# A change to a kernel

A Trainium2 kernel in raw Bass. Each change is traced through the code before it is run; then its result is given, and at the end why.

## The inputs

From the reference program:

~~~python
D_MODEL = 1024
BATCH = 1
SEQ = 512
DEPTH = 1
GRID_W = 64
CTX_LEN = 256
N_MIXERS = 4
EPS = 1e-6
N_MOD = 6
FNET_GROUPS = 4
FNET_GROUP_DIM = D_MODEL // FNET_GROUPS
NA_HEADS = 16
NA_HEAD_DIM = D_MODEL // NA_HEADS
NA_WIN_ROWS = 8
NA_WIN_COLS = 16
SG_CHUNK = 128
SG_GROUPS = 4
SG_DIM = D_MODEL
SG_GROUP_DIM = SG_DIM // SG_GROUPS
ATT_HEADS = 16
ATT_KV_HEADS = 4
ATT_GROUP = ATT_HEADS // ATT_KV_HEADS
ATT_HEAD_DIM = D_MODEL // ATT_HEADS
ATT_Q_BLOCK = 128
ROPE_THETA = 10000.0
FFN_DIM = 2816
FFN_CONV = 3
MIX_WIDTH = D_MODEL
RWKV_WIDTH = MIX_WIDTH // 2
POOL_WIDTH = MIX_WIDTH - RWKV_WIDTH
HEAD_SIZE = 64
N_HEADS = RWKV_WIDTH // HEAD_SIZE
D_DECAY_LORA = max(32, int(round(1.8 * RWKV_WIDTH ** 0.5 / 32)) * 32)
D_AAA_LORA = max(32, int(round(1.8 * RWKV_WIDTH ** 0.5 / 32)) * 32)
D_GATE_LORA = max(32, int(round(0.6 * RWKV_WIDTH ** 0.8 / 32)) * 32)
POOL_WINDOWS = (2, 4, 8, 16)
N_POOL_GROUPS = len(POOL_WINDOWS)
RWKV_COLS = sum(SPLIT_SIZES[:6])
def setup_inputs(seed=0):
    out = dict(first_inputs(seed))
    for name, value in second_inputs(seed + 1).items():
        if name != "x":
            out[name + "_2"] = value
    return out
def setup_inputs(seed=0):
    import zlib
    import numpy as np
    out = dict(_drawn_inputs(seed))
    spreads = {}
    factors = {'b_mod': 4.217,
     'g_norm_mix': 8.0,
     'g_norm_ffn': 7.515,
     'b_ffn_conv': 38.191,
     'w_lora_up_2': 7.835,
     'a0_2': 4.908,
     'ln_b_2': 8.0,
     'k_k_2': 3.08}
    for name, (base, spread) in spreads.items():
        noise = np.random.default_rng([zlib.crc32(name.encode()), seed]).standard_normal(out[name].shape)
        drawn = base * np.exp(spread * noise) if base else spread * noise
        out[name] = jnp.asarray(drawn.astype(out[name].dtype))
    for name, factor in factors.items():
        out[name] = (out[name] * factor).astype(out[name].dtype)
    return out
~~~

## The kernel

This version passes the check below. Parts that the changes do not touch are left out, as marked.

~~~python
from contextlib import ExitStack
import numpy as np
import concourse.bass as bass
from concourse import mybir
P = 128
T = 512
D = 1024
KT = D // P
F = 2816
FT = F // P
TT_ = T // P
FG = 256
NCOS = T // 2 + 2
NSIN = T // 2
NF = NCOS + NSIN
NY = T
# ... lines 17 to 25 left out
KAPPA = float(np.exp(-0.5))
# ... lines 27 to 39 left out
U_FNET = 1
U_UP0 = U_FNET + KT
# ... lines 42 to 49 left out
RING = 4
# ... lines 51 to 65 left out
                  ("pool_scale", len(WINDOWS)), ("g_ffn2", KT), ("g_mid", KT), ("g_last", KT), ("eps", 1), ("gn_eps", 1)):
    VEC[_name] = NVEC
    NVEC += _n
NCONST = 3 * P + len(WINDOWS) * PADW
NMASK = 2 * P
# ... lines 71 to 78 stand in the diff
    return STATS.index(which) + 1
def wm_places():
    last, turns, res = {}, {}, []
    for i in range(6 * KT):
        if i < 2 * KT:
# ... lines 84 to 89 left out
        flag = n if n < 15 else n - 12
        turns[flag] = turns.get(flag, 0) + 1
        res.append((n, flag, turns[flag], last.get(n)))
        last[n] = i
# ... lines 94 to 96 left out
        self.bank, self.AA, self.MBR, self.MK, self.BT, self.KT, self.VT = bank, AA, MBR, MK, BT, KT, VT
        self.GH, self.MT, self.TT, self.X, self.S, self.RP, self.OV = GH, MT, TT, X, S, RP, OV
# ... lines 99 to 106 left out
def cleared_through(name):
    return CLEARS.index(name) + 1
# ... lines 109 to 111 left out
def at(steps, pair, name):
    return pair // 2 * len(steps) + steps.index(name) + 1
# ... lines 114 to 134 left out
def build(nc, a_vec, a_const, a_mask, a_x, a_xt, a_cs, a_wmod, a_w, a_lora, a_pool, out):
# ... lines 136 to 138 left out
    MUL, ADD, SUB, MAX = ALU.mult, ALU.add, ALU.subtract, ALU.max
    with ExitStack() as ctx:
# ... lines 141 to 157 left out
        act_hi = view("act_hi", [P, KT, T], o_act, f32r)
        act_lo = view("act_lo", [P, KT, T], o_act + 4 * KT * T, f32r)
# ... lines 160 to 170 left out
        mods = fresh("mods", [P, 6 * KT])
# ... lines 172 to 175 left out
        c_silu, gain, sh_dc = small[:, 0:8], small[:, 8:16], small[:, 16:24]
        x_ss, gain2, one_minus_ka, g_both = small[:, 24:28], small[:, 28:36], small[:, 36:40], small[:, 40:48]
        y_dc, g_mid2 = small[:, 48:56], small[:, 56:64]
        def v(name, i=0, n=1):
            return vec[:, VEC[name] + i:VEC[name] + i + n]
# ... lines 181 to 192 stand in the diff
        mid_sq = view("mid_sq", [P, T], o_hid + 4 * KT * T)
        wm_ring = view("wm_ring", [P, 3, D], o_misc)
        wm_early = view("wm_early", [P, 4, D], o_x)
        wm_mid = view("wm_mid", [P, 6, D], o_hid + 4 * FT * T)
        wm_mid2 = view("wm_mid2", [P, 2, D], o_hid + 4 * TT_ * D)
# ... lines 198 to 201 left out
        junk = view("junk", [P, D], o_hid + 4 * FT * T + 4 * TT_ * (D + NY))
# ... lines 203 to 251 left out
        ps = ctx.enter_context(nc.psum_tensor("ps", [P, 8, T], f32))
        sems = {}
        def sem(name):
            if name not in sems:
                sems[name] = ctx.enter_context(nc.semaphore(name))
            return sems[name]
        raw_full = [sem(f"raw_full{i}") for i in range(RING)]
        wm_full = [sem(f"wm_full{i}") for i in range(15)]
        wm_place = wm_places()
        def wm_buf(n):
            tensor, first = [x for x in ((wm_ring, 0), (wm_early, 3), (wm_mid, 7), (wm_mid2, 13), (wm_late, 15)) if x[1] <= n][-1]
            return tensor[:, n - first, :]
        mod_accs = {SH1: (mod_acc, None), SC1: (mod_acc2, None), GT1: (mod_acc, SH1), SH2: (mod_acc3, None), SC2: (mod_acc, GT1), GT2: (mod_acc3, SH2)}
        def acc_of(vv):
            return mod_accs[vv][0][:, :]
        def running_sum(vv):
            return ps[:, ACC_BANK:ACC_BANK + 2, :].rearrange("p b t -> p (b t)") if vv in (GT1, SH2, SC2) else acc_of(vv)
# ... lines 269 to 283 left out
        def _(sp):
            sp.dma_start(vec[:, :], a_vec).then_inc(sem("loaded_vec"), 16)
            for t in range(TT_):
                sp.dma_start(x_tok[:, t, :], a_x[t * P:(t + 1) * P, :]).then_inc(sem(f"loaded_x{t}"), 16)
                sp.dma_start(cs_raw[:, t, 0:NSIN + 1], a_cs[:, t, 0:NSIN + 1]).then_inc(sem(f"loaded_cs{t}"), 16)
                sp.dma_start(cs_raw[:, t, NSIN + 1:NY], a_cs[:, t, NCOS + 1:NCOS + NSIN]).then_inc(sem(f"loaded_cs{t}"), 16)
            def load_unit(u):
                if u >= RING:
                    sp.wait_ge(lo_done, u - RING + 1)
                sp.dma_start(raw[:, u % RING, :], a_w[u]).then_inc(raw_full[u % RING], 16)
            def load_wm(i):
# ... lines 295 to 301 stand in the diff
                    sp.dma_start(const[:, :], a_const).then_inc(sem("loaded_once"), 16)
                if i == 6:
                    load_unit(0)
            for u in range(1, RING):
                load_unit(u)
            u = RING
            for i in range(2 * KT, 5 * KT):
                if i == 2 * KT + 3:
                    sp.wait_ge(sem("seq_mm"), KT)
                load_wm(i)
                if i == 2 * KT + WM_MID - 1:
                    sp.wait_ge(sem("wm_used"), 2 * KT)
                    sp.dma_start(xT[:, :, :], a_xt).then_inc(sem("loaded_once"), 16)
                for _ in range(UNITS_BEHIND.get(i, 0)):
# ... lines 316 to 318 left out
            def load_through(first, last):
# ... lines 320 to 324 left out
                if turns > 1:
                    with sp.Fori(0, turns) as i:
                        for j in range(RING):
                            sp.wait_ge(lo_done, i * RING + (n + j - RING + 1))
                            sp.dma_start(raw[:, j, :], a_w[bass.ds(i * RING + (n + j), 1)].rearrange("a p n -> p (a n)")).then_inc(raw_full[j], 16)
                    n += turns * RING
# ... lines 331 to 337 stand in the diff
            for i in range(5 * KT + 4, 6 * KT - 1):
                load_wm(i)
            load_through(U_UP0 + 7, U_UP0 + 11)
            load_wm(6 * KT - 1)
            load_through(U_UP0 + 11, U_UP0 + 20)
            sp.wait_ge(sem("mod_mm"), 6)
            sp.dma_start(lora[:, :, :], a_lora[:, 0:2, :]).then_inc(sem("loaded_lora"), 16)
            sp.dma_start(g_lora[:, :], a_lora[:, 2, :]).then_inc(sem("loaded_lora"), 16)
            sp.dma_start(w_pool[:, :, :], a_pool).then_inc(sem("loaded_lora"), 16)
            load_through(U_UP0 + 20, U_IN + 6)
            sp.wait_ge(sem("stat"), turn_of("f1"))
            sp.dma_start(sumsq[:, 0:NMASK], a_mask[:, P:P + NMASK]).then_inc(sem("loaded_masks"), 16)
            load_through(U_IN + 6, NU)
            for h in range(2):
                for m in range(KT):
                    sp.wait_ge(sem("y_out"), h * KT + m + 1)
                    sp.dma_start(out[m * P:(m + 1) * P, h * HALF:(h + 1) * HALF], act_out[:, m, h * HALF:(h + 1) * HALF]).then_inc(sem("stored"), 16)
            sp.wait_ge(sem("stored"), 16 * 2 * KT)
        @block.gpsimd
        def _(pool):
            def low(u, slot):
                pool.wait_ge(hi_done, u + 1)
                for q in range(LOW_PARTS):
                    c = slice(q * D // LOW_PARTS, (q + 1) * D // LOW_PARTS)
                    ins = nc.gpsimd.tensor_tensor(w_lo[:, slot, c], raw[:, slot, c], w_hi[:, slot, c].bitcast(f32), SUB)
# ... lines 363 to 377 left out
            def sum_squares(stage, u):
                s, done = ffn_sems(stage), stage * FT
                for m in range(1, KT - stage):
# ... lines 381 to 383 left out
                    if m > 1:
                        pool.wait_ge(s["nx_sum"], m - 1)
                    nc.gpsimd.tensor_tensor(sumsq[:, :], sq_buf[:, 0, :] if m == 1 else sumsq[:, :], sq_buf[:, m, :], ADD).then_inc(s["nx_sum"], 1)
                if stage == 1:
# ... lines 388 to 395 stand in the diff
                low(u, u % RING)
                for m in range(n_sum, min(n_sum + (2 if u == U_UP0 else 1), X0_POOL + 1)):
                    pool.wait_ge(sem("x0_sq"), m + 1)
                    if m > 1:
                        pool.wait_ge(sem("x0_sum"), m - 1)
                    nc.gpsimd.tensor_tensor(sumsq[:, :], sumsq[:, :], sq_buf[:, m, :], ADD).then_inc(sem("x0_sum"), 1)
# ... lines 402 to 409 left out
            def pooling(g, win):
# ... lines 411 to 415 left out
                pool.wait_ge(sem("in_read"), IN_ORDER.index(("pool", g)) + 1)
                step(nc.gpsimd.tensor_tensor(pool_b[:, PADW:PADW + 1], x[:, 0:1], ones[:, 0:1], MUL))
                step(nc.gpsimd.tensor_tensor(pool_b[:, PADW + 1:], x[:, 1:T], x[:, 0:T - 1], ADD))
                src, k = pool_b, 2
                while k < win:
                    dst = pool_b if src is not pool_b else pool_c
                    step(nc.gpsimd.tensor_tensor(dst[:, PADW:], src[:, PADW:], src[:, PADW - k:PADW + T - k], ADD))
# ... lines 423 to 426 left out
                nc.gpsimd.tensor_tensor(x, src[:, PADW:], x, SUB).then_inc(sem("pooled"), 1)
# ... lines 428 to 452 left out
            def pair(p):
# ... lines 454 to 472 left out
                for e in (0, 2):
                    r = slice(e * SB, (e + 1) * SB)
# ... lines 475 to 505 left out
            for h in range(2):
                x = slice(h * HALF, (h + 1) * HALF)
                for m in range(1, KT - h):
# ... lines 509 to 511 left out
                    nc.gpsimd.tensor_tensor(sumsq[:, x], sq_buf[:, 0, x] if m == 1 else sumsq[:, x], sq_buf[:, m, x], ADD).then_inc(f2["nx_sum"], 1)
        @block.scalar
        def _(act):
            def after(s, n):
                act.wait_ge(s, n)
            def high(u, slot, turn, first=False):
# ... lines 518 to 520 left out
                nc.scalar.activation(w_hi[:, slot, :], raw[:, slot, :], ACT.Copy).then_inc(hi_done, 1)
            def high_n(u):
                if u < NU:
                    high(u, u % RING, u // RING, u < RING)
            n_chain = [0]
            def chain(ins):
                n_chain[0] += 1
                ins.then_inc(a_chain, 1)
                act.wait_ge(a_chain, n_chain[0])
# ... lines 530 to 532 left out
            for t in range(TT_):
                after(sem(f"loaded_x{t}"), 16)
                chain(nc.scalar.activation(junk[:, :], x_tok[:, t, :], ACT.Square, accum_out=x_ss[:, t:t + 1]))
                nc.scalar.activation(x_ss[:, t:t + 1], x_ss[:, t:t + 1], ACT.Sqrt, bias=v("eps"), scale=1.0 / D).then_inc(sem("x_sd"), 1)
                nc.scalar.activation(xn_hi[:, t * D:(t + 1) * D], x_tok[:, t, :], ACT.Copy).then_inc(sem("in_hi"), 1)
                after(sem(f"loaded_cs{t}"), 32)
                after(sem("x_rstd"), t + 1)
# ... lines 540 to 576 stand in the diff
                after(s_new, m + 1)
                if ready is not None:
                    after(*ready)
                nc.scalar.activation(dst, xT[:, m, :], ACT.Square).then_inc(s_sq, 1)
            def x0_square(m):
                squares(sem("x0_new"), sem("x0_sq"), m, sumsq[:, :] if m == 0 else sq_buf[:, m, :])
            for m in range(KT):
                high_n(U_FNET + m + AHEAD)
# ... lines 585 to 591 left out
            high_n(U_UP0 + AHEAD)
# ... lines 593 to 595 left out
            nc.scalar.activation(x0_wide[:, :, :], norms[:, 0, 0:TT_].unsqueeze(2).to_broadcast([P, TT_, P]), ACT.Copy).then_inc(sem("y_wide"), 1)
            for m in range(KT):
                after(sem("t_new"), m + 1)
                nc.scalar.activation(act_hi[:, m, :], t_buf[:, m % 2, :], ACT.Identity, bias=mod(SH2, m)).then_inc(sem("a_hi"), 1)
            def ffn(stage, u_up, u_dn):
                s, done = ffn_sems(stage), stage * FT
                def up_pair(i, first):
                    for q in range(2):
# ... lines 604 to 608 left out
                        if stage == 0:
                            act.wait_ge(unit_used, u_up + 2 * j + 1)
                            if not first:
                                act.wait_ge(s["hid_lo"], j + (done - 1))
                            nc.scalar.activation(g_buf[:, q, :], ps[:, 2 * q, :], ACT.Identity, bias=b_conv(j), scale=tap(1, j)).then_inc(s["c1"], 1)
                        act.wait_ge(s["act_in"], j + (done + 1))
                        nc.scalar.activation(g_buf[:, q, :], g_buf[:, q, :], ACT.Silu).then_inc(s["silu"], 1)
                        act.wait_ge(s["hid"], j + (done + 1))
                        nc.scalar.activation(hid_hi[:, bass.ds(j * T, T)], g_buf[:, q, :], ACT.Copy).then_inc(s["hid_hi"], 1)
# ... lines 618 to 620 left out
                for kt in range(FT - LAST_KT + RING - AHEAD):
                    high_n(u_dn + kt + AHEAD)
# ... lines 623 to 626 left out
            def next_input(s, m, g):
                if m == KT - 1:
                    high_n(U_IN + 1)
                after(s["x_new"], m + 1)
                nc.scalar.activation(act_hi[:, m, :], xT[:, m, :], ACT.Copy, scale=v(g, m)).then_inc(s["nx_hi"], 1)
                nc.scalar.activation(sq_buf[:, m, :], xT[:, m, :], ACT.Square).then_inc(s["nx_sq"], 1)
                if m == KT - 1:
                    high_n(U_IN + AHEAD - 1)
            after(sem("wm_used"), 5 * KT)
# ... lines 636 to 638 left out
            for m in range(KT):
                if m == KT - 1:
                    high_n(U_UP1 + 1)
                after(s0["x_new"], m + 1)
                nc.scalar.activation(act_hi[:, m, :], xT[:, m, :], ACT.Copy, scale=g_both[:, m:m + 1]).then_inc(s0["nx_hi"], 1)
                nc.scalar.activation(sq_buf[:, m, :], xT[:, m, :], ACT.Square).then_inc(s0["nx_sq"], 1)
                if m == KT - 1:
                    high_n(U_UP1 + AHEAD - 1)
# ... lines 647 to 655 left out
            def own_share(name, p, dst):
                i = IN_SHIFTED.index((name, p))
                after(sem("in_read"), IN_ORDER.index((name, p)) + 1)
# ... lines 659 to 662 left out
                nc.scalar.activation(dst, pads[:, i % 2, 1:T + 1], ACT.Copy, scale=one_minus_mu[:, i:i + 1]).then_inc(sem("in_part"), 1)
            def in_new(name, p=0):
                after(sem("in_new"), IN_SHIFTED.index((name, p)) + 1)
# ... lines 666 to 673 left out
            def exponentials(p):
                after(sem("cs_ready"), p + 1)
                chain(nc.scalar.activation(pchunk[:, p, :], rR[:, p, CH - 1:T:CH], ACT.Exp, scale=-KAPPA))
# ... lines 677 to 685 left out
            def widen(p):
                after(sem("nr_inv"), 1)
                nc.scalar.activation(sq[p].rearrange("q (s k) -> q s k", k=HS), norms[:, p, :].unsqueeze(2).to_broadcast([P, NSYS, HS]), ACT.Copy).then_inc(sem("nr_wide"), 1)
            def gate_out(p):
                after(sem("g_mm"), p + 1)
                nc.scalar.activation(rG[:, p, :], ps[:, 6 + p % 2, :], ACT.Copy).then_inc(sem("g_read"), 1)
            def tri_out(pp):
                after(sem("tri_mm"), 2 * pp + 2)
                src = ps[:, 4 + 2 * pp:6 + 2 * pp, :].rearrange("q h (n t) -> q h n t", t=CH)
                dst = slice(pp * 2 * NSYS, (pp + 1) * 2 * NSYS)
                if pp == 0:
                    for e in range(4):
                        r = slice(e * SB, (e + 1) * SB)
                        ins = nc.scalar.activation(tri_g[r, dst, :].rearrange("q (h n) t -> q h n t", h=2), src[r, :, :, e % 2 * SB:(e % 2 + 1) * SB], ACT.Copy)
# ... lines 700 to 753 left out
            def pair(p):
# ... lines 755 to 772 left out
                did("AVa", nc.scalar.activation(b.AA[:, 0:2, :, HS:P], ps[:, b.bank + 2, 0:HALF].rearrange("q (c h k) -> q c h k", c=2, h=2), ACT.Copy))
# ... lines 774 to 778 left out
                for e in range(4):
                    r = slice(e * SB, (e + 1) * SB)
                    ins = nc.scalar.activation(b.TT[r, :, e * SB:(e + 1) * SB].rearrange("q (h c) t -> q h c t", h=2), systems_of(tri_t, p)[r], ACT.Copy)
# ... lines 782 to 801 left out
                did("wide", nc.scalar.activation(rK[:, p, :].rearrange("q (s k) -> q s k", k=HS), norms[:, p, :].unsqueeze(2).to_broadcast([P, NSYS, HS]), ACT.Copy))
                yield
                yield
            def mix_hi(p):
                nc.scalar.activation(act_hi[:, p, :], rG[:, p, :], ACT.Copy).then_inc(sem("mix_hi"), 1)
            def pool_hi(g):
                after(sem("pool_mm"), g + 1)
                nc.scalar.activation(act_hi[:, PAIRS + g, :], ps[:, g, :], ACT.Copy, scale=v("pool_scale", g)).then_inc(sem("pool_hi"), 1)
            def closing():
                assert U_OUT % RING == 3
                act.wait_ge(tensor_step[1], at(PE_STEPS, PAIRS - 1, "OV"))
                high_n(U_OUT)
# ... lines 814 to 818 left out
                high_n(U_OUT + 1)
# ... lines 820 to 822 left out
                high_n(U_OUT + 2)
# ... lines 824 to 832 left out
                high_n(U_OUT + RING - 1)
# ... lines 834 to 838 left out
            def x2_high(m):
                after(sem("act_free"), m + 1)
                after(sem("x2_new"), m + 1)
                nc.scalar.activation(act_hi[:, m, :], xT[:, m, :], ACT.Copy, scale=v("g_ffn2", m)).then_inc(sem("x2_hi"), 1)
            for m in range(KT - 1):
                if m:
                    high_n(U_OUT + m + AHEAD)
                x2_square(m)
            for m in range(KT):
                if m == 2:
                    high_n(U_OUT + KT - 1 + AHEAD)
# ... lines 850 to 857 left out
            def y_widen(h):
                after(sem("y_inv"), h + 2)
                nc.scalar.activation(y_wide[:, h, :, :], norms[:, h, 0:2].unsqueeze(2).to_broadcast([P, 2, P]), ACT.Copy).then_inc(sem("y_wide"), 1)
            after(s2["silu"], 3 * FT)
            nc.scalar.activation(norms[:, 0, 0:1], v("eps"), ACT.Sqrt)
            for h in range(2):
                x = slice(h * HALF, (h + 1) * HALF)
# ... lines 865 to 873 left out
        def _(ve):
            after = ve.wait_ge
            count = {}
            def chain(ins, name=None):
                s = v_chain if name is None else sem(name)
                count[name] = count.get(name, 0) + 1
                ins.then_inc(s, 1)
                ve.wait_ge(s, count[name])
            def tt(o, a, b, op, name=None):
                chain(nc.vector.tensor_tensor(o, a, b, op), name)
            def stt(o, a, s, b, op0, op1, name=None):
                chain(nc.vector.scalar_tensor_tensor(o, a, s, b, op0, op1), name)
            def tsc(o, a, s1, s2, op0, op1, name=None):
                chain(nc.vector.tensor_scalar(o, a, s1, s2, op0, op1), name)
            def x_inverse(t):
                after(sem("x_sd"), t + 1)
                chain(nc.vector.reciprocal(x_ss[:, t:t + 1], x_ss[:, t:t + 1]), "x_rstd")
            def x_low(t):
                x = slice(t * D, (t + 1) * D)
                after(sem("in_hi"), 2 * t + 1)
                tt(xn_lo[:, x], x_tok[:, t, :], xn_hi[:, x].bitcast(f32), SUB)
            def cs_low(t):
                x = slice(t * NY, (t + 1) * NY)
# ... lines 897 to 915 stand in the diff
            cs_low(0)
            x_inverse(1)
            x_low(1)
            cs_low(1)
            x_inverse(2)
            x_low(2)
            cs_low(2)
            after(sem("c_silu"), 1)
            wm(0)
            x_inverse(3)
# ... lines 926 to 970 stand in the diff
            after(sem("loaded_once"), 2 * 16)
            done = 3 * KT + 2
            def x0_sum(m):
                after(sem("x0_sum"), m - 1)
                after(sem("x0_sq"), m + 1)
                nc.vector.tensor_tensor(sumsq[:, :], sumsq[:, :], sq_buf[:, m, :], ADD).then_inc(sem("x0_sum"), 1)
            for m in range(KT):
                after(unit_used, U_FNET + m + 1)
                stt(xT[:, m, :], ps[:, fnet_bank(m), :], mod(GT1, m), xT[:, m, :], MUL, ADD, "x0_new")
                for i in range(done, done + SUMS_BEHIND[m]):
                    wm(i)
                done += SUMS_BEHIND[m]
                if m == KT - 2:
                    x0_sum(KT - 3)
                    mod_out(SH2)
            assert done == 5 * KT
# ... lines 987 to 990 left out
            def inverse(which, name=None):
                after(sem("sd"), turn_of(which))
                chain(nc.vector.reciprocal(rstd[:, :], rstd[:, :]), name)
            mod_out(SC2)
            stt(gain2, mods[:, SC2 * KT:(SC2 + 1) * KT], 1.0, v("g_ffn", 0, KT), ADD, MUL)
            def a_low(m):
                after(sem("a_hi"), m + 1)
                stt(act_lo[:, m, :], t_buf[:, m % 2, :], mod(SH2, m), act_hi[:, m, :].bitcast(f32), ADD, SUB, "a_lo")
            after(sem("y_bc"), 1)
            for m in range(KT):
                stt(t_buf[:, m % 2, :], xT[:, m, :], gain2[:, m:m + 1], ps[:, 6, :], MUL, MUL, "t_new")
# ... lines 1002 to 1004 left out
            def ffn(stage, u_up):
                s, done = ffn_sems(stage), stage * FT
                def tap(k, j):
                    return vec[:, bass.ds(VEC["conv"] + k * FT + j, 1)]
                def up_pair(i, first):
                    for q in range(2):
                        j = 2 * i + q
                        gate, val, g, u_ = ps[:, 2 * q, :], ps[:, 2 * q + 1, :], g_buf[:, q, :], u_buf[:, q, :]
                        if stage == 0:
                            ve.wait_ge(s["c1"], j + 1)
                            nc.vector.scalar_tensor_tensor(g[:, 1:T], gate[:, 0:T - 1], tap(0, j), g[:, 1:T], MUL, ADD).then_inc(s["c2"], 1)
                            ve.wait_ge(s["c2"], j + 1)
                            nc.vector.scalar_tensor_tensor(g[:, 0:T - 1], gate[:, 1:T], tap(2, j), g[:, 0:T - 1], MUL, ADD).then_inc(s["act_in"], 1)
                            ve.wait_ge(s["silu"], j + (done + 1))
                            ve.wait_ge(unit_used, u_up + 2 * j + 2)
                            nc.vector.tensor_tensor(g, val, g, MUL).then_inc(s["hid"], 1)
                        else:
                            ve.wait_ge(unit_used, u_up + 2 * j + 1)
                            if not first:
                                ve.wait_ge(s["hid_lo"], j + (done - 1))
# ... lines 1025 to 1027 left out
                            ve.wait_ge(s["silu"], j + (done + 1))
                            ve.wait_ge(s["val_read"], j + 1)
                            nc.vector.tensor_tensor(g, g, u_, MUL).then_inc(s["hid"], 1)
                        ve.wait_ge(s["hid_hi"], j + (done + 1))
                        nc.vector.tensor_tensor(hid_lo[:, bass.ds(j * T, T)], g, hid_hi[:, bass.ds(j * T, T)].bitcast(f32), SUB).then_inc(s["hid_lo"], 1)
                if stage == 0:
                    for k in range(KT // 2):
                        wm(GT2 * KT + k)
                up_pair(0, True)
                if stage == 0:
                    for i in range(1, 4):
                        for k in range(KT // 2 + 2 * i - 2, min(KT // 2 + 2 * i, KT)):
                            wm(GT2 * KT + k)
                        up_pair(i, False)
                    mod_out(GT2)
                if stage == 1:
                    ve.wait_ge(sem("sd"), turn_of("f0"))
                    chain(nc.vector.reciprocal(sumsq[:, :], sumsq[:, :]))
                    for m in range(KT):
                        stt(xT[:, m, :], xT[:, m, :], v("g_mid", m), sumsq[:, :], MUL, MUL)
                with ve.Fori(4 if stage == 0 else 1, FT // 2) as i:
                    up_pair(i, False)
                ve.wait_ge(s["hid_lo"], FT + done)
            def next_x(stage, scale, g):
                s, f = ffn_sems(stage), f"f{stage}_"
                gains = g_both if stage == 0 else None if g is None else v(g, 0, KT)
                def low(m):
                    after(s["nx_hi"], m + 1)
                    stt(act_lo[:, m, :], xT[:, m, :], gains[:, m:m + 1], act_hi[:, m, :].bitcast(f32), MUL, SUB, f + "nx_lo")
                def add_square(m):
                    after(s["nx_sq"], m + 1)
                    tt(sumsq[:, :], sumsq[:, :], sq_buf[:, m, :], ADD, f + "nx_sum")
                for m in range(KT):
                    after(s["down_tile"], m + 1)
                    stt(xT[:, m, :], ps[:, m, :], mod(GT2, m) if scale is None else scale, xT[:, m, :], MUL, ADD, f + "x_new")
# ... lines 1063 to 1072 left out
                if stage == 1:
                    after(s["nx_sum"], KT - 2)
                    after(s["nx_sq"], KT)
                    tt(sumsq[:, :], sumsq[:, :], sq_buf[:, KT - 1, :], ADD, f + "sum_all")
                if stage == 0:
                    after(s["nx_sq"], 1)
                    tsc(mid_sq[:, :], sq_buf[:, 0, :], g_mid2[:, 0:1], None, MUL, ALU.bypass)
                    for m in range(1, KT):
                        after(s["nx_sq"], m + 1)
                        stt(mid_sq[:, :], sq_buf[:, m, :], g_mid2[:, m:m + 1], mid_sq[:, :], MUL, ADD, "mid_sum")
                    after(sem("sd"), turn_of("f0"))
                    tsc(rstd[:, :], ps[:, 6, :], EPS / D, EPS * EPS, MUL, ADD)
                    after(sem("stat"), turn_of("mid"))
                    stt(rstd[:, :], ps[:, 7, :], 1.0 / D, rstd[:, :], MUL, ADD, "mid_ms")
                    after(sem("sd"), turn_of("mid"))
                    chain(nc.vector.reciprocal(rstd[:, :], rstd[:, :]))
# ... lines 1089 to 1091 left out
            tt(g_mid2, v("g_mid", 0, KT), v("g_mid", 0, KT), MUL)
            tt(g_both, v("g_mid", 0, KT), v("g_ffn1", 0, KT), MUL, "g_both")
# ... lines 1094 to 1219 left out
            def pair(p):
# ... lines 1221 to 1263 left out
                heads = [(slice(h * HS, (h + 1) * HS)) for h in range(2)]
                for half, k, odd in (("a", 0, 0), ("b", 1, 1)):
                    pe_did(f"MT{half}")
                    after(sem("cleared"), cleared_through(f"MT{p % 2}"))
                    for r in heads:
                        ins = nc.vector.tensor_tensor(b.MT[r, odd:NCH:2, r], bank(k)[r, :].rearrange("q (c t) -> q c t", t=P)[:, :, r],
                                                      ident[r, r].unsqueeze(1).to_broadcast([HS, NCP, HS]), ADD)
# ... lines 1271 to 1273 left out
                for half, k, odd in (("a", 3, 0), ("b", 2, 1)):
                    pe_did(f"N{half}")
                    after(sem("cleared"), cleared_through(f"S{p % 2}"))
                    for r in heads:
                        ins = nc.vector.tensor_tensor(b.S[r, odd:NCH:2, r], bank(k)[r, :].rearrange("q (c t) -> q c t", t=P)[:, :, r],
# ... lines 1279 to 1283 left out
                for c in range(1, NCH - 1):
                    pe_did(f"S{c}")
                    ve_did("Nb")
                    did(f"S{c}", nc.vector.scalar_tensor_tensor(b.S[:, c, :], bank((c + 1) % 2)[:, 0:P], pchunk[:, p, c:c + 1], b.S[:, c, :], MUL, ADD))
# ... lines 1288 to 1291 left out
                chain(nc.vector.tensor_copy(y[:, 0:CH], b.OV[:, 0:CH]))
                did("Y", nc.vector.tensor_tensor(y[:, CH:T], bank(3)[:, CH:T], b.OV[:, CH:T], ADD))
# ... lines 1294 to 1296 left out
                did("yc", nc.vector.scalar_tensor_tensor(y, bank(0), -1.0 / HS, y, MUL, ADD))
# ... lines 1298 to 1305 left out
                stt(y, y, v("ln_b", p), rBonus[:, p, :], ADD, ADD)
                did("out", nc.vector.tensor_tensor(rG[:, p, :], y, rG[:, p, :], MUL))
                yield
            def mix_lo(p):
                after(sem("mix_hi"), p + 1)
                tt(act_lo[:, p, :], rG[:, p, :], act_hi[:, p, :].bitcast(f32), SUB, "mix_lo")
            def pool_lo(g):
                after(sem("pool_hi"), g + 1)
                stt(act_lo[:, PAIRS + g, :], ps[:, g, :], v("pool_scale", g), act_hi[:, PAIRS + g, :].bitcast(f32), MUL, SUB, "pool_lo")
# ... lines 1315 to 1330 left out
            def x2_new(m):
                after(unit_used, U_OUT + m + 1)
                tt(xT[:, m, :], ps[:, m % 4, :], xT[:, m, :], ADD, "x2_new")
            def x2_sum(m):
                after(sem("x2_sq"), m + 1)
                tt(sumsq[:, :], sumsq[:, :], sq_buf[:, m, :], ADD, "x2_sum")
            def x2_low(m):
                after(sem("x2_hi"), m + 1)
                stt(act_lo[:, m, :], xT[:, m, :], v("g_ffn2", m), act_hi[:, m, :].bitcast(f32), MUL, SUB, "x2_lo")
# ... lines 1340 to 1351 left out
            def x_out(h, m):
                x = slice(h * HALF, (h + 1) * HALF)
                after(s2["down_tile"], h * KT + m + 1)
                nc.vector.scalar_tensor_tensor(xT[:, m, x], ps[:, m, x], 0.5, xT[:, m, x], MUL, ADD).then_inc(s2["x_new"], 1)
# ... lines 1356 to 1358 left out
            def y_tile(h, m):
                x = slice(h * HALF, (h + 1) * HALF)
                after(sem("y_bc"), h + 2)
                after(s2["x_new"], h * KT + m + 1)
                nc.vector.scalar_tensor_tensor(act_out[:, m, x], xT[:, m, x], v("g_last", m), ps[:, 1 + h, 0:HALF], MUL, MUL).then_inc(sem("y_out"), 1)
# ... lines 1364 to 1380 left out
        def _(pe):
            after = pe.wait_ge
            def three(o, wh, wl, xh, xl, start, stop, **check):
                nc.tensor.matmul(o, wh, xh, start=start, stop=False, **check)
                nc.tensor.matmul(o, wh, xl, start=False, stop=False, **check)
                return nc.tensor.matmul(o, wl, xh, start=False, stop=stop, **check)
            def blk(slot, b):
# ... lines 1388 to 1396 stand in the diff
            def mod_columns(vv):
                for m in range(KT):
                    mod_column(vv, m)
            def seq(m, k):
                w = slice(k * D + m * P, k * D + (m + 1) * P)
                x = slice(k * NY, (k + 1) * NY)
                last = three(ps[:, seq_bank(m), :], xn_hi[:, w], xn_lo[:, w], cs_hi[:, x], cs_lo[:, x], k == 0, k == TT_ - 1)
                if k == TT_ - 1:
                    last.then_inc(sem("seq_mm"), 1)
            for k in range(TT_):
                after(sem("cs_lo"), k + 1)
                for m in range(KT - 1):
                    seq(m, k)
# ... lines 1410 to 1431 stand in the diff
                    if ready is not None:
                        after(*ready(k))
                    if column_of is not None and k >= KT // 2:
                        mod_column(column_of, 2 * k - KT)
                        mod_column(column_of, 2 * k - KT + 1)
                    last = three(ps[:, bank, :], *blk(slot, k), act_hi[:, k, :], act_lo[:, k, :], k == 0, k == KT - 1)
                    if k == 0 and owed is not None:
                        owed()
# ... lines 1440 to 1446 stand in the diff
                return (sem("f_lo_pool"), k + 1) if k < F_POOL else (sem("f_lo"), k - F_POOL + 1)
            def tile_by_tile(s):
                return lambda k: (s, k + 1)
            MOD_TILES = {3: GT1, 6: SH2}
            for m in range(KT):
                if m >= 5:
                    after(sem("x0_new"), m - 4)
                unit_by_output(U_FNET + m, (U_FNET + m) % RING, fnet_bank(m), f_lows if m == 0 else None, given_back(sem("chan_mm"), 1) if m == 0 else None, MOD_TILES.get(m))
            def stat(s_sum, n, bank=6, sums=sumsq[:, :]):
                after(s_sum, n)
                nc.tensor.matmul(ps[:, bank, :], ones, sums, start=True, stop=True).then_inc(sem("stat"), 1)
            after(sem("x0_sum"), KT - 1)
            for t in range(TT_):
                last = nc.tensor.matmul(ps[:, 2, t:t + 1], sumsq[:, t * P:(t + 1) * P], ones[:, 0:1], start=True, stop=True)
            last.then_inc(sem("y_stat"), 1)
            mod_columns(SC2)
# ... lines 1463 to 1466 left out
            def ffn(stage, u_up, u_dn, ready, mid, owed=None):
                s, done = ffn_sems(stage), stage * FT
                def up_pair(i, first):
                    for q in range(2):
                        j = 2 * i + q
                        for h in range(2):
                            off = u_up + 2 * q + h
                            if not first:
                                if stage == 0:
                                    pe.wait_ge(s["act_in"] if h == 0 else s["hid"], j + (done - 1))
                                else:
                                    pe.wait_ge(s["act_in"] if h == 0 else s["val_read"], j + (done if h == 0 else 0) - 1)
                            entry = first and q == 0 and h == 0
                            unit_by_output(4 * i + off, off % RING, 2 * q + h, ready if entry else None, owed if entry else None)
                        if first and q == 0 and stage > 0:
                            mid()
                def entry_step(n, k):
# ... lines 1484 to 1488 left out
                    last = three(ps[:, n, :], *blk(u % RING, k), act_hi[:, k, :], act_lo[:, k, :], k == 0, k == KT - 1)
# ... lines 1490 to 1508 left out
                def down(kt, u, slot, x, start, stop, signal=True):
                    after(lo_done, u + 1)
                    after(s["hid_lo"], kt + (done + 1))
                    for m in range(KT):
                        last = three(ps[:, m, :], *blk(slot, m), hid_hi[:, x], hid_lo[:, x], start, stop)
                    last.then_inc(unit_used, 1)
                after(lo_done, u_dn + 1)
                for m in (4, 5, 6, 7, 0, 1, 2, 3):
                    if m == 0:
                        after(s["hid"], FT + done)
                    last = three(ps[:, m, :], *blk(u_dn % RING, m), hid_hi[:, 0:T], hid_lo[:, 0:T], True, False)
                last.then_inc(unit_used, 1)
                for kt in range(1, 4):
                    down(kt, u_dn + kt, (u_dn + kt) % RING, slice(kt * T, (kt + 1) * T), False, False)
# ... lines 1523 to 1526 left out
                for kt in range(4 * turns, FT - LAST_KT):
                    down(kt, u_dn + kt, (u_dn + kt) % RING, slice(kt * T, (kt + 1) * T), False, False)
# ... lines 1529 to 1531 left out
                after(s["hid_lo"], FT + done)
                def tile(m, kt):
                    x = slice(kt * T, (kt + 1) * T)
                    return three(ps[:, m, :], *blk((u_dn + kt) % RING, m), hid_hi[:, x], hid_lo[:, x], False, kt == FT - 1)
# ... lines 1536 to 1541 left out
            def part(u, kt, m, h, stop):
                x = slice(kt * T + h * HALF, kt * T + (h + 1) * HALF)
                return three(ps[:, m, h * HALF:(h + 1) * HALF], *blk(u % RING, m), hid_hi[:, x], hid_lo[:, x], False, stop, skip_group_check=h == 1)
# ... lines 1545 to 1583 left out
            ffn(0, U_UP0, U_DN0, tile_by_tile(sem("a_lo")), lambda: mod_columns(GT2))
# ... lines 1585 to 1670 left out
            def pair(p):
# ... lines 1672 to 1720 left out
                def systems(half):
                    c0 = 0 if half == "a" else 2
# ... lines 1723 to 1835 left out
            ffn(2, U_UP2, U_DN2, tile_by_tile(sem("x2_lo")), lambda: stat(sem("x2_sum"), KT - 1), given_back(sem("act_free"), 1))
# ... lines 1837 to 1859 left out
def kernel(**inputs):
# ... lines 1861 to 1877 left out
    units = np.concatenate(
# ... lines 1879 to 1900 left out
~~~

## The check

Each version is built for the chip and then run in the instruction-level simulator with its race detector on. The run must end, and the outputs must be finite and agree with the reference within bounds. A version can fail by a data race, a semaphore race, a deadlock, NaN or inf, wrong values, a read of memory that it has not written, or a refusal by the build. The simulator fills memory that was never written with NaN and refuses most reads of bytes that still belong to an earlier tile.

## Change 1, to the kernel above

~~~diff
--- before.py
+++ after.py
@@ -71,8 +71,13 @@
 def seq_bank(m):
     return m % 7
 ACC_BANK = 4
+DC_BANK = 3
+def high_turn(t):
+    return t + 1 + (t > 1) + (t > 2)
+def chan_bank(t):
+    return (t + 1) % 7
 def fnet_bank(m):
-    return (6, 0, 1, 2, 3)[m % 5]
+    return (2, 3, 6, 0, 1)[m % 5]
 WM_MID = 11
 STATS = ("f0", "mid", "f1", "x2", "f2")
 def turn_of(which):
@@ -181,12 +186,21 @@
         def mod(which, m):
             return mods[:, which * KT + m:which * KT + m + 1]
         SH1, SC1, GT1, SH2, SC2, GT2 = range(6)
+        MOD_ORDER = (SC1, SH1, GT1, SH2, SC2, GT2)
+        def mod_turn(vv):
+            return MOD_ORDER.index(vv) + 1
         x_tok = view("x_tok", [P, TT_, D], o_act)
         cs_raw = view("cs_raw", [P, TT_, NY], o_act + 4 * TT_ * D)
         y_raw = view("y_raw", [P, KT, NY], o_act)
         xn_hi, xn_lo = hid_hi[:, 0:TT_ * D], hid_lo[:, 0:TT_ * D]
         cs_hi, cs_lo = (h[:, TT_ * D:TT_ * (D + NY)] for h in (hid_hi, hid_lo))
         y_hi, y_lo = (h[:, TT_ * (D + NY):TT_ * (D + NY) + KT * NY] for h in (hid_hi, hid_lo))
+        def dc_column(y):
+            return y.rearrange("p (m f) -> p m f", f=NY)[:, :, 0]
+        def dc_tiles(tiles_):
+            return tiles_[:, :, 0].rearrange("p (g m) -> p m g", m=2)
+        def dc_products():
+            return ps[:, DC_BANK, 0:KT].rearrange("p (m g) -> p m g", m=2)
         f_buf = view("f_buf", [P, KT, T], o_hid)
         q_buf = view("q_buf", [P, 4, NSIN], o_hid + 4 * (TT_ * (D + NY) + KT * NY))
         sq_buf = view("sq_buf", [P, KT, T], o_hid)
@@ -295,7 +309,7 @@
                 n, flag, _, before = wm_place[i]
                 if before is not None:
                     sp.wait_ge(sem("wm_used"), before + 1)
-                sp.dma_start(wm_buf(n), a_wmod[i]).then_inc(wm_full[flag], 16)
+                sp.dma_start(wm_buf(n), a_wmod[MOD_ORDER[i // KT] * KT + i % KT]).then_inc(wm_full[flag], 16)
             for i in range(2 * KT):
                 load_wm(i)
                 if i == 3:
@@ -331,7 +345,7 @@
                 while n < last:
                     load_unit(n)
                     n += 1
-            sp.wait_ge(sem("chan_mm"), KT)
+            sp.wait_ge(sem("chan_mm"), KT + 1)
             for i in range(5 * KT, 5 * KT + 4):
                 load_wm(i)
             load_through(u, U_UP0 + 7)
@@ -388,8 +402,8 @@
                     low(u, u % RING)
             low_through(0, U_FNET + 1)
             for t in range(F_POOL):
-                pool.wait_ge(sem("f_hi"), t + 1)
-                nc.gpsimd.tensor_tensor(act_lo[:, t, :], f_buf[:, t, :], act_hi[:, t, :].bitcast(f32), SUB).then_inc(sem("f_lo_pool"), 1)
+                pool.wait_ge(sem("f_hi"), high_turn(t))
+                nc.gpsimd.tensor_tensor(act_lo[:, t, 1:T], f_buf[:, t, 1:T], act_hi[:, t, 1:T].bitcast(f32), SUB).then_inc(sem("f_lo_pool"), 1)
             low_through(U_FNET + 1, U_FNET + AHEAD + SQ_LAG)
             n_sum = 1
             for u in range(U_FNET + AHEAD + SQ_LAG, U_UP0 + AHEAD):
@@ -540,37 +554,44 @@
                 nc.scalar.activation(cs_hi[:, t * NY:(t + 1) * NY], cs_raw[:, t, :], ACT.Copy, scale=x_ss[:, t:t + 1]).then_inc(sem("in_hi"), 1)
             high_n(0)
             after(sem("cs_lo"), TT_)
-            for m in range(KT):
+            def y_out(m):
                 after(sem("seq_mm"), m + 1)
                 nc.scalar.activation(y_raw[:, m, :], ps[:, seq_bank(m), :], ACT.Copy).then_inc(sem("y_raw"), 1)
-            high_n(1)
             def y_high(m):
                 nc.scalar.activation(y_hi[:, m * NY + 1:(m + 1) * NY], y_raw[:, m, 1:NY], ACT.Copy, scale=gain[:, m:m + 1]).then_inc(sem("y_hi"), 1)
             def q_out(t):
                 after(sem("chan_mm"), t + 1)
                 if t >= 4:
                     after(sem("f_new"), t - 3)
-                nc.scalar.activation(q_buf[:, t % 4, :], ps[:, 2 * (t % 3) + 1, 0:NSIN], ACT.Copy).then_inc(sem("q_new"), 1)
+                nc.scalar.activation(q_buf[:, t % 4, :], ps[:, chan_bank(t), NSIN:T], ACT.Copy).then_inc(sem("q_new"), 1)
             def f_high(t):
                 after(sem("f_new"), t + 1)
-                nc.scalar.activation(act_hi[:, t, :], f_buf[:, t, :], ACT.Copy).then_inc(sem("f_hi"), 1)
+                nc.scalar.activation(act_hi[:, t, 1:T], f_buf[:, t, 1:T], ACT.Copy).then_inc(sem("f_hi"), 1)
+            for m in range(KT - 1):
+                y_out(m)
             after(sem("gain_dc"), 1)
             y_high(0)
+            y_high(1)
+            y_out(KT - 1)
+            for m in range(2, KT):
+                y_high(m)
+            high_n(1)
+            for t in range(4):
+                q_out(t)
+            f_high(0)
+            q_out(4)
+            f_high(1)
+            q_out(5)
             after(sem("gain_dc"), 2)
-            nc.scalar.activation(y_hi.rearrange("p (m f) -> p m f", f=NY)[:, :, 0], y_dc, ACT.Copy).then_inc(sem("y_hi"), 1)
-            for m in range(1, 6):
-                y_high(m)
-            q_out(0)
-            q_out(1)
-            y_high(6)
-            y_high(7)
-            q_out(2)
-            for t in range(3, KT):
-                q_out(t)
-                f_high(t - 3)
-                if t == 5:
-                    high_n(2)
-            for t in range(KT - 3, KT):
+            nc.scalar.activation(dc_column(y_hi), y_dc, ACT.Copy).then_inc(sem("f_hi"), 1)
+            f_high(2)
+            q_out(6)
+            after(sem("chan_mm"), KT + 1)
+            nc.scalar.activation(dc_tiles(act_hi), dc_products(), ACT.Copy).then_inc(sem("f_hi"), 1)
+            f_high(3)
+            q_out(7)
+            high_n(2)
+            for t in range(4, KT):
                 f_high(t)
             high_n(3)
             def squares(s_new, s_sq, m, dst, ready=None):
@@ -897,19 +918,19 @@
                 after(sem("in_hi"), 2 * t + 2)
                 stt(cs_lo[:, x], cs_raw[:, t, :], x_ss[:, t:t + 1], cs_hi[:, x].bitcast(f32), MUL, SUB, "cs_lo")
             def wm(i):
-                vv, k = divmod(i, KT)
+                vv, k = MOD_ORDER[i // KT], i % KT
                 n, flag, turn, _ = wm_place[i]
                 run = running_sum(vv)
                 acc = acc_of(vv) if k == KT - 1 else run
                 after(wm_full[flag], 16 * turn)
                 if k == (0 if vv == GT2 else KT - 1) and mod_accs[vv][1] is not None:
-                    after(sem("mod_mm"), mod_accs[vv][1] + 1)
+                    after(sem("mod_mm"), mod_turn(mod_accs[vv][1]))
                 if k == 0:
                     tsc(acc, wm_buf(n), c_silu[:, 0:1], None, MUL, ALU.bypass, "wm_used")
                 else:
                     stt(acc, wm_buf(n), c_silu[:, k:k + 1], run, MUL, ADD, "wm_used")
             def mod_out(vv):
-                after(sem("mod_mm"), vv + 1)
+                after(sem("mod_mm"), mod_turn(vv))
                 tt(mods[:, vv * KT:(vv + 1) * KT], ps[:, 7, vv * KT:(vv + 1) * KT], v("b_mod", vv * KT, KT), ADD, "mod_read")
             x_inverse(0)
             x_low(0)
@@ -926,45 +947,46 @@
             wm(1)
             x_low(3)
             cs_low(3)
-            for i in range(2, 2 * KT):
+            for i in range(2, KT + 3):
                 wm(i)
-                if i == KT + 5:
-                    mod_out(SH1)
-                    tsc(sh_dc, mods[:, SH1 * KT:(SH1 + 1) * KT], float(T), None, MUL, ALU.bypass)
             mod_out(SC1)
             stt(gain, mods[:, SC1 * KT:(SC1 + 1) * KT], 1.0, v("g_mix", 0, KT), ADD, MUL, "gain_dc")
-            after(sem("y_raw"), KT)
+            def y_low(m):
+                after(sem("y_hi"), m + 1)
+                stt(y_lo[:, m * NY + 1:(m + 1) * NY], y_raw[:, m, 1:NY], gain[:, m:m + 1], y_hi[:, m * NY + 1:(m + 1) * NY].bitcast(f32), MUL, SUB, "y_lo")
+            def f_sums(t):
+                after(sem("q_new"), t + 1)
+                f, q, c = f_buf[:, t, :], q_buf[:, t % 4, 1:NSIN], ps[:, chan_bank(t), 0:NSIN]
+                tt(f[:, 1:NSIN], c[:, 0:NSIN - 1], q, SUB)
+                chain(nc.vector.tensor_copy(f[:, NSIN:NSIN + 1], c[:, NSIN - 1:NSIN]))
+                tt(f[:, NSIN + 1:T][:, ::-1], c[:, 0:NSIN - 1], q, ADD, "f_new")
+            def f_low(t):
+                after(sem("f_hi"), high_turn(t))
+                tt(act_lo[:, t, 1:T], f_buf[:, t, 1:T], act_hi[:, t, 1:T].bitcast(f32), SUB, "f_lo")
+            for m in range(KT):
+                y_low(m)
+            f_sums(0)
+            for i in range(KT + 3, 2 * KT):
+                wm(i)
+            f_sums(1)
+            mod_out(SH1)
+            tsc(sh_dc, mods[:, SH1 * KT:(SH1 + 1) * KT], float(T), None, MUL, ALU.bypass)
             tt(y_dc, y_raw[:, :, 0], gain, MUL)
             tt(y_dc, y_dc, sh_dc, ADD, "gain_dc")
-            def y_low(m):
-                after(sem("y_hi"), m + (2 if m else 1))
-                stt(y_lo[:, m * NY + 1:(m + 1) * NY], y_raw[:, m, 1:NY], gain[:, m:m + 1], y_hi[:, m * NY + 1:(m + 1) * NY].bitcast(f32), MUL, SUB, "y_lo")
-            def f_sums(t):
-                b = 2 * (t % 3)
-                after(sem("q_new"), t + 1)
-                f, q = f_buf[:, t, :], q_buf[:, t % 4, 1:NSIN]
-                tt(f[:, 1:NSIN], ps[:, b, 1:NSIN], q, SUB)
-                chain(nc.vector.tensor_copy(f[:, 0:NSIN + 1:NSIN], ps[:, b, 0:NSIN + 1:NSIN]))
-                tt(f[:, NSIN + 1:T][:, ::-1], ps[:, b, 1:NSIN], q, ADD, "f_new")
-            def f_low(t):
-                after(sem("f_hi"), t + 1)
-                tt(act_lo[:, t, :], f_buf[:, t, :], act_hi[:, t, :].bitcast(f32), SUB, "f_lo")
-            y_low(0)
-            after(sem("y_hi"), 2)
-            tt(y_lo.rearrange("p (m f) -> p m f", f=NY)[:, :, 0], y_dc, y_hi.rearrange("p (m f) -> p m f", f=NY)[:, :, 0].bitcast(f32), SUB)
-            for m in range(1, 6):
-                y_low(m)
-            f_sums(0)
-            f_sums(1)
-            y_low(6)
-            y_low(7)
-            for t in range(2, KT):
+            f_sums(2)
+            after(sem("f_hi"), 3)
+            tt(dc_column(y_lo), y_dc, dc_column(y_hi).bitcast(f32), SUB, "y_lo")
+            f_sums(3)
+            f_sums(4)
+            after(sem("f_hi"), 5)
+            tt(dc_tiles(act_lo), dc_products(), dc_tiles(act_hi).bitcast(f32), SUB, "y_lo")
+            for t in range(5, KT):
                 f_sums(t)
             for t in range(F_POOL, KT):
                 f_low(t)
             for i in range(2 * KT, 3 * KT):
                 wm(i)
-            after(sem("chan_mm"), KT)
+            after(sem("chan_mm"), KT + 1)
             for i in range(3 * KT, 3 * KT + 2):
                 wm(i)
             mod_out(GT1)
@@ -1388,9 +1410,9 @@
                 return w_hi[:, slot, b * P:(b + 1) * P], w_lo[:, slot, b * P:(b + 1) * P]
             def mod_column(vv, m):
                 if m == 0:
-                    after(sem("wm_used"), KT * (vv + 1))
-                    if vv:
-                        after(sem("mod_read"), vv)
+                    after(sem("wm_used"), KT * mod_turn(vv))
+                    if mod_turn(vv) > 1:
+                        after(sem("mod_read"), mod_turn(vv) - 1)
                 last = nc.tensor.matmul(ps[:, 7, vv * KT + m:vv * KT + m + 1], acc_of(vv)[:, m * P:(m + 1) * P], ones[:, 0:1], start=True, stop=True)
                 if m == KT - 1:
                     last.then_inc(sem("mod_mm"), 1)
@@ -1410,22 +1432,31 @@
             after(sem("loaded_once"), 16)
             after(sem("y_raw"), 1)
             for k in range(TT_):
+                if k < 2:
+                    for m in range(4 * k, 4 * k + 4):
+                        mod_column(SC1, m)
                 seq(KT - 1, k)
-                mod_column(SH1, 2 * k)
-                mod_column(SH1, 2 * k + 1)
-            mod_columns(SC1)
             after(lo_done, U_DFT + 1)
             for t in range(KT):
                 g, mm = divmod(t, 2)
-                b = 2 * (t % 3)
                 after(sem("y_lo"), 2 * g + 2)
-                if t >= 3:
-                    after(sem("f_new"), t - 2)
-                for f, c0, n in ((0, 0, NCOS), (1, NSIN, NSIN)):
+                after(sem("y_raw"), min(t + 2, KT))
+                if t == KT - 1:
+                    after(sem("f_new"), 1)
+                for f, c0 in ((0, 1), (1, NSIN)):
                     for kk in range(2):
-                        x = slice((2 * g + kk) * NY + c0, (2 * g + kk) * NY + c0 + n)
-                        last = three(ps[:, b + f, 0:n], *blk(0, 4 * f + 2 * kk + mm), y_hi[:, x], y_lo[:, x], kk == 0, kk == 1)
+                        x = slice((2 * g + kk) * NY + c0, (2 * g + kk) * NY + c0 + NSIN)
+                        last = three(ps[:, chan_bank(t), f * NSIN:(f + 1) * NSIN], *blk(0, 4 * f + 2 * kk + mm), y_hi[:, x], y_lo[:, x], kk == 0, kk == 1)
                 last.then_inc(sem("chan_mm"), 1)
+            mod_columns(SH1)
+            after(sem("y_lo"), KT + 1)
+            after(sem("f_new"), 3)
+            for mm in range(2):
+                for kk in range(2):
+                    x = slice(kk, KT, 2)
+                    last = three(ps[:, DC_BANK, 4 * mm:4 * mm + 4], *blk(0, 2 * kk + mm), dc_column(y_hi)[:, x], dc_column(y_lo)[:, x], kk == 0, kk == 1)
+            last.then_inc(sem("chan_mm"), 1)
+            after(sem("y_lo"), KT + 2)
             def unit_by_output(u, slot, bank, ready=None, owed=None, column_of=None):
                 after(lo_done, u + 1)
                 for k in range(KT):
@@ -1440,7 +1471,7 @@
                 last.then_inc(unit_used, 1)
             def given_back(s_done, units):
                 def owed():
-                    after(s_done, KT)
+                    after(s_done, KT + 1 if units == 1 else KT)
                     pe.sem_inc(unit_used, units)
                 return owed
             def f_lows(k):
~~~

### Trace

1. The hunks, in order.
- Banks: adds `DC_BANK = 3`, `high_turn`, `chan_bank(t) = (t + 1) % 7`; `fnet_bank` becomes (2,3,6,0,1).
- Views: `MOD_ORDER` = SC1, SH1, GT1, SH2, SC2, GT2; `mod_turn`; `dc_column`, `dc_tiles`, `dc_products`.
- sp: `a_wmod` index permuted; `chan_mm` wait becomes KT + 1.
- pool: `f_hi` wait uses `high_turn`; columns 1:T only.
- act: `y_out`, `y_high`, `q_out`, `f_high` reordered; two DC copies counted on `f_hi`.
- vector: `wm`, `mod_out` by turn; `y_low`, `f_sums` reordered; the `y_raw` wait goes; two DC lows counted on `y_lo`.
- pe: `mod_column` by turn, SC1 first; channel loop with new banks; DC matmuls; `given_back` waits `KT + 1 if units == 1 else KT`.

2. Modulation order. SP loads place i from row `MOD_ORDER[i // KT] * KT + i % KT`, and `wm(i)` derives the same vv and k. Trips i = 0, 8 and 47 give SC1/0, SH1/0 and GT2/7 on both sides. PE waits `wm_used` 8 for SC1, then 16 and `mod_read` 1 for SH1, then 24 and 2 for GT1. `mod_out(SC1)` and `mod_out(SH1)` wait `mod_mm` 1 and 2. GT1's last product writes `mod_acc` after `mod_mm` 2, when SH1 has been read. These agree. The placement of `mod_acc2`, now written earlier, is left out.

3. Bank reuse in the channel loop. The chan banks are 1,2,3,4,5,6,0,1. Trip t=0 waits `y_raw` 2, so bank 1 is drained. Trip t=5 waits 7, so bank 6 is drained. Trip t=6 waits 8, so the second use of bank 0 by seq 7 is drained. Trip t=7 reuses bank 1 after `f_new` 1, and `f_sums(0)` had itself waited `q_new` 1. DC bank 3 held t=2 and is guarded by `f_new` 3. No two engines meet on a bank here.

4. Banks of the FNET units: 2,3,6,0,1,2,3,6. Unit 0 writes bank 2 after `y_lo` 10, which vector issues after `f_sums(4)` has chained, so t=1 is read. Unit 1 takes bank 3 after both DC reads: ACT's gives `f_hi` 5 and vector's gives `y_lo` 10. Units 2 to 4 follow unit 0's `f_lows`; vector's `f_low` comes after every `f_sums`. Unit 5 waits `x0_new` 1. `ACC_BANK` 4 and 5 are first written by `wm(16)`, after all `f_sums` on vector. Closed.

5. DC arithmetic. Tile t = 2g + mm takes inputs 2g + kk; `dc_column(y_hi)[:, kk::2]` gives four columns over g, with weights `2 * kk + mm`, the cosine block. Output `4 * mm + g` matches `dc_products` and `dc_tiles`. The cosine run starts at column 1 for 256 columns, so `c[0:255]` holds frequencies 1 to 255 and `c[255]` frequency 256; `q` at 1:256 starts past the spare column. The groups in a bank run one after another on disjoint columns, so a second start costs the finished one nothing.

6. Does `f_high` overwrite live `y_raw`, which shares `o_act` with `act_hi`? `f_high(0)` waits `f_new` 1, which comes after every `y_low`. Column 0 stays untouched, since only 1:T is written, until `dc_tiles(act_hi)`. That waits `chan_mm` 9, which needs `y_lo` 9, after `y_dc` was formed. Column 0 is safe.

7. Counts on `f_hi`. ACT order is f0=1, f1=2, DC column=3, f2=4, DC tiles=5, f3=6, f4=7, f7=10. `high_turn` gives 1,2,4,6,7,...,10. Vector's waits for 3 and 5 match.

8. A cycle at the front? ACT waits `gain_dc` 2 after `q_out(5)`. Vector supplies it after `f_sums(1)` and `mod_mm` 2. PE supplies that after t=7, which needs `y_lo` 8, `y_raw` 8 and `f_new` 1, all earlier on their engines. ACT's `chan_mm` 9 needs `y_lo` 9 and `f_new` 3, both reachable. No cycle.

9. ACT reading its own output. `y_out(m)` writes `y_raw` and signals it; `y_high(m)` reads it on ACT. Formerly `y_high(1)` onward stood behind `gain_dc` 2, which vector raised after `after(sem("y_raw"), KT)`. Now `gain_dc` 1 carries only PE's `y_raw` 1, which covers m=0. For m=7, `y_out(KT - 1)` is followed by `y_high(2)` to `y_high(7)` with no wait. In-order issue is not completion, and the Trainium skill's vector page says same-engine read-after-write needs a semaphore, though it measured one intervening Vector instruction clearing the stale read. Five instructions stand between here. Whether the detector reports this distance is uncertain; it remains a possible data race.

10. `given_back`. The first use is `given_back(sem("chan_mm"), 1)`: `chan_mm` has 8 tile increments plus one for DC, so 9 is reached. The condition keys on `units`, not on the semaphore. The last printed `ffn` call is `ffn(2, ..., given_back(sem("act_free"), 1))`, also with units 1. Its wait therefore rises from 8 to 9.

11. Can `act_free` reach 9? Its increments stand in left-out lines. Printed consumers are `x2_high(m)`, waiting `m + 1` up to 8, one for each `act_hi` tile, and the old `given_back`, waiting KT. The owed `unit_used` increment fits a final output unit whose eight k steps signal `act_free` in its place, just as `chan_mm` replaced it for the DFT unit. The diff adds no increment to `act_free`. At 8, PE stops in the entry of stage 2 at `after(s_done, KT + 1)`, after k=0. It then never issues the remaining matmuls or `sem_inc(unit_used, 1)`. Nothing else can raise `act_free`.

12. Weighing. Banks, DC values, modulation turns and the first-phase waits hold. Two faults remain: the unsynchronised `y_raw` read on ACT, earlier in time but dependent on how same-engine distance is judged, and the raised `act_free` wait, which blocks on every schedule if the total is eight, as the printed uses indicate. The forecast is a hang of PE at the start of the last FFN stage, with a data race as the alternative.

Verdict before the run: it deadlocks (chance of passing: 8 in 100).

### Result

The version failed with a data race.

~~~text
RaceCondition: Single-core race (core 0)
READ(y_raw_65) without proper synchronization with prior op WRITE(y_raw_65) which is Activation instruction #21, but this READ is only synchronized with Activation instructions through #20.
Prior Instruction I-1044 : ACT Activation wait:S[seq_mm]>=2 out=[dt.float32@y_raw_65_set+512:[[4096, 128], [1, 512]]] in=[dt.float32@ps_set+512:[[4096, 128], [1, 512]], 0, 1, 0] func=ActivationFunctionType.Copy  update:S[y_raw]++1
Current Instruction I-1057 : ACT Activation out=[dt.float32r@hid_hi_55_set+6657:[[11264, 128], [1, 511]]] in=[dt.float32@y_raw_65_set+513:[[4096, 128], [1, 511]], 0, dt.float32@small_62_set+9:[[64, 128], [1, 1]], 0] func=ActivationFunctionType.Copy  update:S[y_hi]++1
~~~

## Trying a fix

Step 9 found this: I-1044 is `y_out(1)` (`seq_mm` >= 2, offset 512), I-1057 `y_high(1)` (offset 513, gain column `small`+9). Waiting `y_raw` m + 1 inside `y_high` covers every tile. Steps 10 and 11 found `given_back` over-waiting `act_free`; only `chan_mm` gained an increment, so the condition must follow the semaphore.

~~~diff
--- before.py
+++ after.py
@@ -559,4 +559,5 @@
                 nc.scalar.activation(y_raw[:, m, :], ps[:, seq_bank(m), :], ACT.Copy).then_inc(sem("y_raw"), 1)
             def y_high(m):
+                after(sem("y_raw"), m + 1)
                 nc.scalar.activation(y_hi[:, m * NY + 1:(m + 1) * NY], y_raw[:, m, 1:NY], ACT.Copy, scale=gain[:, m:m + 1]).then_inc(sem("y_hi"), 1)
             def q_out(t):
@@ -1472,5 +1473,5 @@
             def given_back(s_done, units):
                 def owed():
-                    after(s_done, KT + 1 if units == 1 else KT)
+                    after(s_done, KT + 1 if s_done is sem("chan_mm") else KT)
                     pe.sem_inc(unit_used, units)
                 return owed
~~~

Each `y_high(m)` now follows the completed `y_out(m)`, and `y_hi` carries that order to vector's `y_low` and `y_dc`. Every new wait stands after its increment on ACT, so no cycle arises. `act_free` again waits for eight, as in the passing kernel, while `chan_mm` waits for nine. The remaining risks are the left-out placement of `mod_acc2` and how the detector judges column 0 reads beside `f_high` writes of columns 1:T. A pass is more likely than not. Chance of passing: 72 in 100.

The patched version passed the check.

The run confirms that the `y_raw` race is gone; the patched version was not run on a chip. The waits cure the fault and keep the new order; only the one for m=0 repeats an existing order. The restored `act_free` count was never tested alone, and calling nine too many rested on left-out lines. "only `chan_mm` gained an increment" is too wide: `f_hi` and `y_lo` gained some too.

## Why change 1 failed

An ACT read needs proven completion of the earlier ACT write; issue order does not count for this race detector. Before the change, `y_high(1)` and the later calls stood behind `gain_dc` 2, which vector raised after `after(sem("y_raw"), KT)`.

Chip harm is unclear. The Trainium skill's vector page asks for a semaphore on a same-engine read-after-write, yet measured one intervening Vector instruction removing the stale read. Six ACT instructions stand between the reported pair.

The trace in hindsight. Step 9 found the mechanism and step 12 ranked it second. Step 9 left the distance open, letting a VectorE stale-read measurement weaken the ordering rule. It traced m=7 where the first uncovered read is m=1. The last `y_raw` count carried to ACT was 1, through `gain_dc` 1, and no further wait stood between that wait and the read, so the race was there on every schedule. It also comes long before the last FFN stage, so step 12 should not have put the late hang first.

That hang stays likely but unshown: the first run stopped before it, and the patched version had already restored the wait for eight. Its pass shows that eight is reached, not that nine is out of reach, because the increments of `act_free` are left out.

To carry over. When a reordering moves a same-engine read to an earlier semaphore, work out which write count that semaphore proves and compare it with the first read behind it. Intervening instructions on ScalarE are not an ordering to this race detector.
